# A change to a kernel

A Trainium2 kernel in raw Bass. Each change is traced through the code before it is run; then its result is given, and at the end why.

## The inputs

From the reference program:

~~~python
D_MODEL = 1024
BATCH = 1
SEQ = 256
DEPTH = 2
HEAD_DIM = 64
ROT_DIM = HEAD_DIM // 4
ROPE_THETA = 500000.0
NORM_EPS = 1e-6
NEG_INF = -1e30
Q_BLOCK = 128
NSA_HEADS = 8
NSA_GROUPS = 2
NSA_HPG = NSA_HEADS // NSA_GROUPS
CMP_LEN = 32
CMP_STRIDE = 16
CMP_HIDDEN = 256
SLC_LEN = 64
SLC_TOPN = 8
WINDOW = 256
SB_HEADS = 8
GLA_HEADS = 4
GLA_DK = 64
GLA_DV = 128
GLA_RANK = 16
GLA_TAU = 16.0
GLA_CHUNK = 64
FOX_HEADS = 8
BRANCH_WIDTH = 512
N_BRANCH = 4
D_FF = 4 * D_MODEL
NSA_QW = NSA_HEADS * HEAD_DIM
NSA_KVW = NSA_GROUPS * HEAD_DIM
SB_W = SB_HEADS * HEAD_DIM
FOX_W = FOX_HEADS * HEAD_DIM
SPLITS = (NSA_QW, NSA_KVW, NSA_KVW, NSA_KVW, NSA_KVW, NSA_KVW, NSA_KVW, NSA_HEADS * 3,
          SB_W, SB_W, SB_W,
          GLA_HEADS * GLA_DK, GLA_HEADS * GLA_DK, GLA_HEADS * GLA_DV, GLA_RANK, GLA_HEADS * GLA_DV,
          FOX_W, FOX_W, FOX_W, FOX_HEADS,
          N_BRANCH * D_MODEL)
D_IN = sum(SPLITS)
GRID_W = 64
CTX_LEN = 256
N_MIXERS = 2
GQA_HEADS = 16
def setup_inputs(seed=0):
    out = dict(first_inputs(seed))
    for name, value in second_inputs(seed + 1).items():
        if name != "x":
            out[name + "_2"] = value
    return out
def setup_inputs(seed=0):
    import zlib
    import numpy as np
    out = dict(_drawn_inputs(seed))
    spreads = {}
    factors = {'b_gate': 8.0,
     'nsa_cmp_pos_k': 8.0,
     'nsa_cmp_pos_v': 2.741,
     'gla_b_alpha': 3.336,
     'gla_norm': 6.631,
     'fox_b_f': 2.712,
     'norm_final': 2.959,
     'ctx_2': 3.538,
     'gqa_q_norm_2': 8.0,
     'gqa_k_norm_2': 8.0,
     'mla_q_norm_2': 8.0,
     'mla_kv_norm_2': 8.0}
    for name, (base, spread) in spreads.items():
        noise = np.random.default_rng([zlib.crc32(name.encode()), seed]).standard_normal(out[name].shape)
        drawn = base * np.exp(spread * noise) if base else spread * noise
        out[name] = jnp.asarray(drawn.astype(out[name].dtype))
    for name, factor in factors.items():
        out[name] = (out[name] * factor).astype(out[name].dtype)
    return out
~~~

## The kernel

This version passes the check below. Parts that the changes do not touch are left out, as marked.

~~~python
from contextlib import ExitStack
import numpy as np
import concourse.bass as bass
from concourse import mybir
F32, BF16, I32, U16 = mybir.dt.float32, mybir.dt.bfloat16, mybir.dt.int32, mybir.dt.uint16
F32R = mybir.dt.float32r
ACT = mybir.ActivationFunctionType
ALU = mybir.AluOpType
AX = mybir.AxisListType
P = 128
D, S, DEPTH = 1024, 256, 2
KD = D // P
TT = S // P
HD = 64
# ... lines 15 to 25 left out
HEADS, KV_HEADS = 16, 4
# ... lines 27 to 38 left out
SLOT = 528 * KD
N_SLOTS = 4
SPLIT_HALF = 2 * D
# ... lines 42 to 98 left out
    at, parts, n = {}, [], 0
    for name, a in tables.items():
        at[name] = (n, a.shape[1])
# ... lines 102 to 109 left out
        self.full = sem(label + "_full")
# ... lines 111 to 113 left out
    def claim(self, pe, name):
        i = self.order[name]
        assert i == self.filled, (name, i, self.filled)
        self.filled += 1
        if i >= self.n:
            pe.wait_ge(self.free_sems[i % self.n], i // self.n)
        return self.bank(name)
    def arrived(self, eng, name):
        eng.wait_ge(self.full, self.order[name] + 1)
        return self.bank(name)
    def taken(self, eng, *names):
        for name in names:
            i = self.order[name]
            eng.wait_ge(self.free_sems[i % self.n], i // self.n + 1)
    def free(self, name):
        return self.free_sems[self.order[name] % self.n]
class Weights:
    def __init__(self, sem, label, ring, slots, tiles, before={}):
        self.tiles, self.ring, self.slots, self.before = tiles, ring, slots, before
        self.order = {tile[0]: i for i, tile in enumerate(tiles)}
        self.loaded = [sem(f"{label}_loaded{s}") for s in range(N_SLOTS)]
        count, self.ready, held, self.last = [0] * N_SLOTS, [], {}, []
        for i, (_, _, _, sources, _) in enumerate(tiles):
            count[slots[i]] += 16 * len(sources)
            self.ready.append(count[slots[i]])
            self.last.append(held.get(slots[i]))
            held[slots[i]] = i
    def slot(self, i):
        _, k, n, _, _ = self.tiles[i]
        return self.ring[:, self.slots[i], 0:k * n].rearrange("p (k n) -> p k n", k=k)
    def load(self, sp, first=0, stop=None):
        for i, (name, _, _, sources, _) in list(enumerate(self.tiles))[first:stop]:
            if self.last[i] is not None:
                sp.wait_ge(*self.tiles[self.last[i]][4])
            if name in self.before:
                sp.wait_ge(*self.before[name])
            for part, src in sources:
                sp.dma_start(self.slot(i)[part], src).then_inc(self.loaded[self.slots[i]], 16)
    def arrived(self, pe, name):
        i = self.order[name]
        pe.wait_ge(self.loaded[self.slots[i]], self.ready[i])
        return self.slot(i)
class Split:
    def __init__(self, sem, label, weights, ring_low, buffers, parts, freed):
        self.weights, self.ring_low, self.buffers, self.freed, self.parts = weights, ring_low, buffers, freed, parts
        self.order = {part[0:2]: i for i, part in enumerate(parts)}
        self.high_made, self.cut = sem(label + "_high_made"), sem(label + "_cut")
    def part(self, i, low):
        name, _, axis, start, size = self.parts[i]
        at = self.weights.order[name]
        _, k, n, _, _ = self.weights.tiles[at]
        slot = self.weights.slots[at]
        slot = self.ring_low[slot][:, 0:k * n] if low else self.weights.ring[:, slot, 0:k * n]
        tile = slot.rearrange("p (k n) -> p k n", k=k)
        return tile[:, start:start + size, :] if axis == "k" else tile[:, :, start:start + size]
    def high(self, i):
        _, k, n = self.part(i, True).shape
        return self.buffers[i % len(self.buffers)][:, 0:k * n].rearrange("p (k n) -> p k n", k=k)
    def round_high(self, nc, pool, i):
        self.weights.arrived(pool, self.parts[i][0])
        if i >= len(self.buffers):
            pool.wait_ge(*self.freed[i - len(self.buffers)])
        nc.gpsimd.tensor_copy(self.high(i), self.part(i, False)).then_inc(self.high_made, 1)
    def make_low(self, nc, dve, *which):
        for i in which:
            if i < len(self.parts):
                dve.wait_ge(self.high_made, i + 1)
                nc.vector.tensor_tensor(self.part(i, True), self.part(i, False), self.high(i).bitcast(F32), ALU.subtract)\
                    .then_inc(self.cut, 1)
    def arrived(self, pe, name, which):
        i = self.order[name, which]
        pe.wait_ge(self.cut, i + 1)
        return self.high(i), self.part(i, True)
def product(nc, out, a, b, start, stop):
    nc.tensor.matmul(out, a[0], b[1], start=start, stop=False)
    nc.tensor.matmul(out, a[1], b[0], start=False, stop=False)
    return nc.tensor.matmul(out, a[0], b[0], start=False, stop=stop)
class Chain:
    def __init__(self, eng, sem):
        self.eng, self.sem, self.n = eng, sem, 0
# ... lines 194 to 198 left out
    def __init__(self, whole, at=0):
        self.whole, self.at = whole, at
    def take(self, *dims):
        n = int(np.prod(dims))
        part = self.whole[:, self.at:self.at + n]
        self.at += -(-n // 8) * 8
        assert self.at <= self.whole.shape[1], ("SBUF work space", self.at)
        if len(dims) == 1:
            return part
        names = "abcde"[:len(dims)]
        spec = f"p ({' '.join(names)}) -> p {' '.join(names)}"
        return part.rearrange(spec, **{c: d for c, d in zip(names, dims)})
def first_layer(nc, l, T, dram, out, sem, chip):
    x, consts, masks = chip["x"], chip["consts"], chip["masks"]
    cos, sin, silu_c = chip["cos"], chip["sin"], chip["silu_c"]
    work = Carver(chip["work"])
    cols = work.take(N_ROWS)
    w_alpha, fox_b = work.take(GLA_H * HD), work.take(8)
    hT = work.take(KD, S)
# ... lines 218 to 244 left out
    yT = work.take(4 * 4, S)
# ... lines 246 to 268 left out
    rounded = chip["rounded"]
# ... lines 270 to 274 left out
    hT_low = rounded("hT_low", after_hT - KD * S, KD, S)
# ... lines 276 to 296 left out
    NJ = len(jobs)
    PAIRS = NJ // 2
# ... lines 299 to 327 left out
    PROJ = Banks(sem, "proj", chip["psum"][0:2], proj_uses)
# ... lines 329 to 332 left out
    OT = Banks(sem, "out", chip["psum"][6:8],
               ["go0", "go1"] + [f"o_{k}{c}" for c in range(HALF_HEADS) for k in ("nsa", "fox", "sb")]
               + ["down2", "down3"])
    def done(name):
        return PROJ.full, PROJ.order[name] + 1
# ... lines 338 to 345 left out
        for at, n in enumerate(BRANCHES):
# ... lines 347 to 366 left out
    tiles = [*q_tiles, cmp_tile, in_tile("kwg", KS0 + 256, 280, "vwg"), in_tile("kvs", KS0, 256, "vs"),
# ... lines 368 to 388 left out
    W = Weights(sem, "w", chip["ring"], slots, tiles, {"up1": done("wo11")})
# ... lines 390 to 404 left out
    Y = Split(sem, "in", W, chip["ring_low"], chip["ring_high"], parts, freed)
    halves = [(f"up{i}", b, "n", 2 * P * b, 2 * P) for i in range(8) for b in range(2)]
    halves += [(f"down{i}", b, "k", 2 * b, 2) for i in range(8) for b in range(2)]
    X = Split(sem, "ff", W, chip["ring_low"], early_high + late_high, halves,
# ... lines 409 to 444 left out
    with nc.Block() as block:
        @block.sync
        def _(sp):
# ... lines 448 to 459 left out
            sp.wait_ge(*done("xT3"))
            sp.dma_start(wk1_sb, wk1).then_inc(wk1_in, 16)
            W.load(sp, 3, back_at)
            sp.wait_ge(*done("g31"))
# ... lines 464 to 467 left out
        def _(pe):
            def mm(out, lhsT, rhs, start, stop):
                return nc.tensor.matmul(out, lhsT, rhs, start=start, stop=stop)
# ... lines 471 to 473 left out
            def gemm_T(out, w, cols):
                for k in range(KD):
                    last = product(nc, out, [part[:, k, cols] for part in w], [part[:, k, :] for part in mixer_x],
                                   k == 0, k == KD - 1)
                return last
# ... lines 479 to 525 left out
            gemm_T(ps[:, 0:S], w, slice(0, P)).then_inc(PROJ.full, 1)
# ... lines 527 to 558 left out
            gemm_T(PROJ.claim(pe, "ga")[0:GLA_RANK, 0:S], Y.arrived(pe, "glag", 0), slice(0, GLA_RANK)).then_inc(PROJ.full, 1)
# ... lines 560 to 647 left out
            for t in range(TT):
# ... lines 649 to 654 left out
                last.then_inc(OT.full, 1)
# ... lines 656 to 711 left out
            def output(m):
# ... lines 713 to 732 left out
                if last_of:
                    last.then_inc(OT.full, 1)
# ... lines 735 to 743 left out
            def filler(i):
                w = Y.arrived(pe, f"gate{i // 4}", i % 4 // 2 * 256)
                ps = PROJ.claim(pe, f"g{i}")
                gemm_T(ps[:, 0:S], w, slice(i % 2 * P, i % 2 * P + P)).then_inc(PROJ.full, 1)
# ... lines 748 to 822 left out
            for i in range(8):
                for b in range(2):
                    w = X.arrived(pe, f"down{i}", b)
                    pe.wait_ge(hidden_ready, 2 * i + b + 1)
                    for k in range(2):
                        c = 4 * i + 2 * b + k
                        for t in range(TT):
                            for h in range(2):
                                last = product(nc, downs[2 * t + h][:, :], [part[:, c, t * P:(t + 1) * P] for part in (hidden_high, hidden_low)],
                                               [part[:, k, 512 * h:512 * h + 512] for part in w], c == 0, c == FFK - 1)
                                if c == FFK - 1:
                                    last.then_inc((SC, OT)[t].full, 1)
# ... lines 835 to 837 left out
        def _(act):
# ... lines 839 to 843 left out
            def take(name, out, in_=slice(None), **kw):
                ps = PROJ.arrived(act, name)
                copy(out, ps[:, in_], **kw).then_inc(PROJ.free(name), 1)
            def row_scale(ready):
# ... lines 848 to 851 left out
                f(rstd, stat, ACT.Sqrt, scale=1.0 / D, bias=eps).then_inc(rstd_ready, 1)
# ... lines 853 to 948 left out
            def filler(i):
# ... lines 950 to 952 left out
                if i in (2, 3):
# ... lines 954 to 957 left out
                    copy(yT[:, 8:12, t * P:(t + 1) * P], src, scale=cols[:, ROW_GLN:ROW_GLN + 1]).then_inc(PROJ.free(f"gyT{t}"), 1)
# ... lines 959 to 992 left out
            def output(m):
                kind, c, _ = jobs[2 * m]
                if kind != "slc":
# ... lines 996 to 999 left out
                    copy(yT[:, at + c, :], ps[:, 0:S]).then_inc(OT.free(f"o_{group}{c}"), 1)
# ... lines 1001 to 1017 left out
            copy(sb_high[:, :, :], yT[:, 4:8, :]).then_inc(y_rounded, 1)
# ... lines 1019 to 1036 left out
        def _(pool):
            for i in range(len(parts)):
                Y.round_high(nc, pool, i)
            pool.wait_ge(*done(f"br{BRANCHES[-1]}_{KD // 2 - 1}"))
            for i in range(2):
                X.round_high(nc, pool, i)
            pool.wait_ge(*done("wo11"))
# ... lines 1044 to 1046 left out
        def _(dve):
# ... lines 1048 to 1130 left out
            def prepare(n):
# ... lines 1132 to 1135 left out
                vec.tensor_tensor(d.rearrange("p (n j) -> p n j", j=2 * h), b,
                                  b[:, :, h - 1:h].to_broadcast([P, 512 // (2 * h), 2 * h]), ALU.subtract).then_inc(lv_diff, 1)
# ... lines 1138 to 1158 left out
            def cmp_scores(g):
# ... lines 1160 to 1165 left out
                vec.tensor_tensor(pc, pc, st.unsqueeze(3).to_broadcast([P, 4, TT, N_CMP]), ALU.subtract).then_inc(cmp_in, 1)
# ... lines 1167 to 1198 left out
            vec.scalar_tensor_tensor(log_f, fox_t, 0.0, log_f, ALU.min, ALU.subtract).then_inc(fox_ready, 1)
# ... lines 1200 to 1202 left out
            for t in range(TT):
# ... lines 1204 to 1209 left out
                last.then_inc(OT.free(f"go{t}"), 1)
# ... lines 1211 to 1233 left out
            def cut_y(n, c):
# ... lines 1235 to 1242 left out
                vec.tensor_tensor(y_low[:, part, :], yT[:, part, :], high.bitcast(F32), ALU.subtract).then_inc(y_cut, 1)
# ... lines 1244 to 1254 left out
            def cut_mixed(fc):
                part = slice(2 * fc, 2 * fc + 2)
                dve.wait_ge(mixed_rounded, fc + 1)
                vec.scalar_tensor_tensor(mixed_low[:, part, :], mixedT[:, part, :], 0.5, mixed_high[:, part, :].bitcast(F32),
                                         ALU.mult, ALU.subtract).then_inc(mixed_cut, 1)
            def add_out(h):
                for t in range(TT):
                    ps = PROJ.arrived(dve, f"wo{h}{t}")
                    part = x[:, t, 512 * h:512 * h + 512]
                    vec.tensor_tensor(part, part, ps[:, :], ALU.add).then_inc(PROJ.free(f"wo{h}{t}"), 1)
# ... lines 1265 to 1312 left out
    work = Carver(chip["work"])
# ... lines 1314 to 1317 left out
    angle, turns, part = work.take(S), work.take(S), work.take(S)
# ... lines 1319 to 1387 left out
def second_block(nc, T, dram, out, sem, chip):
    x, consts, mod, cols2 = chip["x"], chip["consts"], chip["mod"], chip["cols2"]
    work = Carver(chip["work"])
    xc = work.take(TT, D)
    hT = work.take(KD, 2 * S)
    gate_rows = work.take(2, D)
    ln_rows = work.take(2, D)
# ... lines 1395 to 1400 left out
    late = work.at
    gate_src = z.rearrange("p a b -> p (a b)").rearrange("p (k j) -> p k j", k=KD)
    grid_swap, grid_cos, grid_sin = grid[:, 0:P], grid[:, P:P + S], grid[:, P + S:P + 2 * S]
    g = Carver(chip["work"], late)
# ... lines 1405 to 1408 left out
    g_turn = g.take(4, 6, S)
    g_yT = g.take(KD, 2 * S)
    before = Carver(g_turn.rearrange("p a b c -> p (a b c)"))
    g_sq, g_rs, g_rot = before.take(2, 512), before.take(2, 512), before.take(S)
    g_prob = hT.rearrange("p k s -> p (k s)").rearrange("p (a b) -> p a b", a=8)
    g_turn = [g_turn[:, n] for n in range(4)]
    nf_row, nf_junk = (g_yT.rearrange("p a b -> p (a b)")[:, n * D:(n + 1) * D] for n in range(2))
    m = Carver(chip["work"], late)
    m_kT = m.take(HEADS, 2 * S)
    m_qT = m.take(HEADS, S)
    m_v = m.take(4, HEADS * HD)
    m_cq, m_ckv = m.take(3, S), m.take(2, 2 * S)
    early, spare = Carver(hT.rearrange("p a b -> p (a b)")), Carver(chip["work"], m.at - 7 * S)
# ... lines 1422 to 1426 left out
    m_sqkv = flat_xc[:, 0:4 * S].rearrange("p (c s) -> p c s", c=2)
    m_sqq = m_qT[:, 0:3, :]
# ... lines 1429 to 1435 stand in the diff
    hidden = Carver(chip["work"], at).take(KD, 2 * S)
    hidden_low, hidden_high = rounded("hidden_low2", at, KD, 2 * S), rounded("hidden_high2", at + KD * 2 * S, KD, 2 * S)
# ... lines 1438 to 1441 left out
        at = ((i * MOD_PARTS + part) * KD + k) * 2 + s
        return mod[:, at:at + 1]
    NT = [4, 2]
    UNITS = [3, 2]
    LAG = [3, 2]
    PAIRS = HEADS // 2
# ... lines 1448 to 1450 left out
    SPLIT_TILE = (0, NT[0] - 1)
# ... lines 1452 to 1456 left out
    for i in range(DEPTH):
        streams = NT[i] // TT
        if i == 0:
            proj += [f"{i}xT{t}{h}" for t in XT_ORDER[i] for h in range(2)]
            proj += ["0v0"] + gate_fills(0, "ga", 0) + ["0v1"] + gate_fills(0, "ga", 1)
# ... lines 1462 to 1464 left out
        else:
            proj += [f"1xT{t}{h}" for t in range(TT) for h in range(2)] + ["1cq0"] + gate_fills(1, "ga", 0) + ["1cq1"]
            proj += [f"1xT{t}{h}" for t in range(TT, 2 * TT) for h in range(2)] + ["1ckv0", "1ckv1", "1kpe"]
# ... lines 1468 to 1470 left out
        units = [(2 * c, u) for c in range(PAIRS) for u in range(UNITS[i])]
# ... lines 1472 to 1474 left out
        outs += [f"{i}o{c}" for c in range(PAIRS)] + [f"{i}wo{t}{h}" for t in range(NT[i]) for h in range(2)]
        proj += [f"{i}hT{t}{h}" for t in range(NT[i]) for h in range(2) if (i, t) != SPLIT_TILE]
        score += [f"{i}hT{t}{h}" for t in range(NT[i]) for h in range(2) if (i, t) == SPLIT_TILE]
# ... lines 1478 to 1487 left out
    PROJ = Banks(sem, "proj2", chip["psum"][0:2], proj)
    SC = Banks(sem, "score2", chip["psum"][2:4], score)
    PT = Banks(sem, "turn2", chip["psum"][4:6], turned)
    OT = Banks(sem, "out2", chip["psum"][6:8], outs)
    SCORE = (SC, PROJ)
    def down_banks(h, t):
        return ((SC, OT), (PT, PROJ))[h][t // 2]
# ... lines 1495 to 1498 left out
    def done(bank, name):
        return bank.full, bank.order[name] + 1
    def up_done(i, q, j, b):
        return done(PROJ, f"{i}up{q}_{(4 * j + 2 * b + 1) // UP_PER[i]}")
# ... lines 1503 to 1508 left out
    tiles = [("0kv", KD, kvw, [(whole, w_qkv[:, :, qw:qw + kvw])], done(PROJ, "0a1"))]
    tiles += [(f"0q{j}", KD, 512, [(whole, w_qkv[:, :, 512 * j:512 * j + 512])], done(PROJ, f"0a{4 * j + 5}"))
              for j in range(2)]
    for i in range(DEPTH):
        if i == 1:
            tiles += [("1cq", KD, Q_RANK, [(whole, w_in[:, :, 0:Q_RANK])], done(PROJ, "1cq1")),
                      ("1ckv", KD, KV_RANK + PE_DIM, [(whole, w_in[:, :, Q_RANK:])], done(PROJ, "1kpe")),
                      ("1ukv", 4, HEADS * HD, [((slice(None), 2 * e + k, slice(None)), w_ukv[k, e])
                                               for e in range(2) for k in range(2)], done(PROJ, "1v7"))]
            tiles += [(f"1uq{j}", 3, uq_half, [(whole, w_uq[:, :, uq_half * j:uq_half * (j + 1)])],
                       done(PROJ, f"1qf{4 * j + 3}")) for j in range(2)]
        w_o = chunked(dram[("gqa_w_o_2", "mla_w_o_2")[i]][0])
        w1, w2 = chunked(dram["mlp_w1_2"][i]), chunked(dram["mlp_w2_2"][i])
        last = NT[i] - 1
        tiles += [(f"{i}wo{h}", KD, 512, [(whole, w_o[:, :, 512 * h:512 * h + 512])], done(OT, f"{i}wo{last}{h}"))
                  for h in range(2)]
        for q in range(QUARTERS):
            for j in range(2):
                at = (2 * q + j) * 512
                tiles.append((f"{i}up{q}{j}", KD, 512, [(whole, w1[:, :, at:at + 512])], up_done(i, q, j, 1)))
                halves += [(f"{i}up{q}{j}", b, "n", 2 * P * b, 2 * P) for b in range(2)]
                freed += [up_done(i, q, j, b) for b in range(2)]
            for h in range(2):
                tiles.append((f"{i}down{q}{h}", KD, 512, [(whole, w2[:, KD * q:KD * q + KD, 512 * h:512 * h + 512])],
# ... lines 1533 to 1539 stand in the diff
    grid_in = sem("grid_in")
    ln_in = sem("ln_in")
    out_in = sem("out_done")
# ... lines 1543 to 1549 left out
    k_copied = sem("k_copied")
    max_ready = sem("max_ready2")
    prob_ready = sem("prob_ready2")
# ... lines 1553 to 1559 stand in the diff
    kpe_zero = sem("kpe_zero")
    act_self, dve_self = sem("act_self2"), sem("dve_self2")
    ln_order = [(i, j, t) for i in range(DEPTH) for j in range(2) for t in range(NT[i])]
    ln_count = {key: n + 1 for n, key in enumerate(ln_order)}
    gate_order = [(i, kind, s) for i in range(DEPTH) for kind in ("ga", "gm") for s in range(NT[i] // TT)]
# ... lines 1565 to 1567 left out
    cut_base = [0, NT[0]]
# ... lines 1569 to 1572 left out
    def buffers(i):
        return ((g_prob, g_turn, g_yT, 2 * S), (m_prob, m_turn, m_yT, S))[i]
# ... lines 1575 to 1581 left out
    with nc.Block() as block:
        @block.sync
        def _(sp):
            sp.dma_start(xc, dram["ctx_2"].rearrange("b (t p) d -> p (b t) d", p=P)).then_inc(ctx_in, 16)
            W.load(sp, 0, 1)
# ... lines 1587 to 1589 left out
            W.load(sp, 1)
# ... lines 1591 to 1595 left out
        def _(pe):
            def mm(o, lhsT, rhs, start, stop):
                return nc.tensor.matmul(o, lhsT, rhs, start=start, stop=stop)
# ... lines 1599 to 1604 left out
                        last = turn(ps[:, k * P:k * P + P], tok[t][:, (4 * h + k) * P:(4 * h + k + 1) * P])
                    last.then_inc(banks.full, 1)
            def turn_tiles(i, which):
# ... lines 1608 to 1614 stand in the diff
                    ps = PROJ.claim(pe, name)
                    for k in range(4):
                        last = turn(ps[:, k * P:k * P + P], gate_src[:, 4 * h + k, :])
                    last.then_inc(PROJ.full, 1)
            def gemm_T(o, w, cols, n=2 * S, chunks=KD, src=None):
                src = hT if src is None else src
                for k in range(chunks):
# ... lines 1622 to 1645 stand in the diff
                            .then_inc(SC.full, 1)
                    if n >= 2:
# ... lines 1648 to 1650 left out
            def mla_project():
                w = W.arrived(pe, "1cq")
                for j in range(2):
                    ps = PROJ.claim(pe, f"1cq{j}")
                    for b in range(2 - j):
                        c = 2 * j + b
                        last = gemm_T(ps[:, b * S:b * S + S], w, slice(c * P, c * P + P), S)
# ... lines 1658 to 1661 left out
                w = W.arrived(pe, "1ckv")
                for j in range(2):
                    gemm_T(PROJ.claim(pe, f"1ckv{j}")[:, :], w, slice(j * P, j * P + P)).then_inc(PROJ.full, 1)
                gemm_T(PROJ.claim(pe, "1kpe")[HD:MLA_QK, :], w, slice(KV_RANK, KV_RANK + PE_DIM)).then_inc(PROJ.full, 1)
# ... lines 1666 to 1680 left out
                w = W.arrived(pe, "1ukv")
                pe.wait_ge(normed, NORMED + 1)
                for j in range(8):
                    gemm_T(PROJ.claim(pe, f"1kn{j}")[:, :], w[:, 0:2], slice(j * P, j * P + P), chunks=2, src=m_ckv)\
# ... lines 1685 to 1705 left out
            def operands(i, h):
                if i == 0:
                    rows, kv = slice(h % 2 * HD, h % 2 * HD + HD), h // (HEADS // KV_HEADS)
                    return g_qT[rows, h // 2, :], g_kT[rows, kv, :], g_v[:, :, kv * HD:kv * HD + HD]
                return m_qT[0:MLA_QK, h, :], m_kT[0:MLA_QK, h, :], m_v[:, :, h * HD:h * HD + HD]
            def attention(i):
                prob, turned_p = buffers(i)[0:2]
                U = UNITS[i]
                for n in range(PAIRS * U + LAG[i] + 1):
# ... lines 1715 to 1729 left out
                    if LAG[i] <= n < PAIRS * U + LAG[i]:
# ... lines 1731 to 1739 left out
                    if n > LAG[i] and (n - LAG[i]) % U == 0:
                        c = (n - LAG[i]) // U - 1
                        PT.taken(pe, *[f"{i}t{h}_{u}" for u in range(U) for h in (2 * c, 2 * c + 1)])
                        ps = OT.claim(pe, f"{i}o{c}")
# ... lines 1744 to 1749 left out
                        last.then_inc(OT.full, 1)
            for i in range(DEPTH):
                yT, n_tok = buffers(i)[2:]
                turn_tiles(i, XT_ORDER[i] if i == 0 else XT_ORDER[i][0:TT])
                if i == 0:
                    gqa_project()
                    pe.wait_ge(k_copied, 8)
                else:
                    mla_project()
# ... lines 1759 to 1771 stand in the diff
                        turn_tile([f"{i}hT{t - 1}{h}" for h in range(2)], t - 1)
                per = UP_PER[i]
                src = [part[:, :, 0:n_tok] for part in (hT_high, hT_low)]
                def up_part(ps, n, cols):
                    w = X.arrived(pe, f"{i}up0{n // 4}", n // 2 % 2)
                    rows = slice(n % 2 * P, n % 2 * P + P)
                    for k in range(KD):
                        last = product(nc, ps[:, cols], [part[:, k, rows] for part in w],
# ... lines 1780 to 1782 left out
                if split:
                    pe.wait_ge(hT_cut, cut_base[i] + NT[i] - 1)
# ... lines 1785 to 1790 left out
                    turn_tile([f"{i}hT{t}{h}" for h in range(2)], t, SC)
                pe.wait_ge(hT_cut, cut_base[i] + NT[i])
                for q in range(QUARTERS):
                    for n in range(KD // per):
# ... lines 1795 to 1798 left out
                        for b in range(per):
# ... lines 1800 to 1802 left out
                            for k in range(KD):
                                last = product(nc, ps[:, b * n_tok:(b + 1) * n_tok], [part[:, k, cols] for part in w],
                                               [part[:, k, :] for part in src], k == 0, k == KD - 1)
                        last.then_inc(PROJ.full, 1)
                        for s in range(NT[i] // TT):
                            if q == 0 and n == GM_AT[s]:
                                turn_gate(i, "gm", s)
                    for h in range(2):
                        order = [(b, t) for b in range(2) for t in range(NT[i])]
# ... lines 1812 to 1826 left out
        def _(act):
# ... lines 1828 to 1831 left out
            def modulate(i, name, t, part, high=None, banks=PROJ):
                ps = banks.arrived(act, name)
                for k in range(4):
                    if high is not None:
                        f(high[:, k, t * P:t * P + P], ps[:, k * P:k * P + P], ACT.Identity,
                          scale=mod_col(i, part + 1, k, t // TT), bias=mod_col(i, part, k, t // TT))
                    last = f(hT[:, k, t * P:t * P + P], ps[:, k * P:k * P + P], ACT.Identity,
                             scale=mod_col(i, part + 1, k, t // TT), bias=mod_col(i, part, k, t // TT))
                last.then_inc(banks.free(name), 1)
# ... lines 1841 to 1893 left out
            def attention(i):
                prob, turned_p, yT = buffers(i)[0:3]
                U = UNITS[i]
                for n in range(PAIRS * U + LAG[i] + 1):
                    if n < PAIRS * U:
# ... lines 1899 to 1909 left out
                    if LAG[i] <= n < PAIRS * U + LAG[i]:
# ... lines 1911 to 1920 left out
                    if n > LAG[i] and (n - LAG[i]) % U == 0:
                        c = (n - LAG[i]) // U - 1
                        ps = OT.arrived(act, f"{i}o{c}")
                        copy(yT[:, c, :], ps[:, 0:yT.shape[2]]).then_inc(OT.free(f"{i}o{c}"), 1)
# ... lines 1925 to 1927 left out
            act.dma_start(nf_row, dram["norm_final"].partition_broadcast(P)).then_inc(gain_in, 16)
            for t in range(TT):
                link(f(nf_junk, x[:, t, :], ACT.Square, accum_out=nf_stat[:, t:t + 1]))
            f(nf_stat, nf_stat, ACT.Sqrt, scale=1.0 / D, bias=eps).then_inc(nf_scale, 1)
            act.wait_ge(mod_ready, 1)
# ... lines 1933 to 1939 stand in the diff
                attention(i)
                for t in range(NT[i] + 1):
                    if t < NT[i]:
                        ln_rstd(i, 0, t)
                    if t >= 1:
                        modulate(i, f"{i}hT{t - 1}0", t - 1, 3, hT_high, SC if (i, t - 1) == SPLIT_TILE else PROJ)
                per = UP_PER[i]
                for q in range(QUARTERS):
                    for n in range(KD // per):
# ... lines 1949 to 1955 left out
                        for s in range(NT[i] // TT):
                            if q == 0 and n == GM_AT[s]:
                                take_gate(i, "gm", s)
                for t in range(NT[i] - 1 if i == 0 else NT[i]):
                    ln_rstd(i, 1, t)
        @block.vector
        def _(dve):
# ... lines 1963 to 1973 left out
            def modulate(i, name, t, part, high=None, banks=PROJ):
                ps = banks.arrived(dve, name)
                for k in range(4):
                    if high is not None:
                        vec.tensor_scalar(high[:, 4 + k, t * P:t * P + P], ps[:, k * P:k * P + P],
                                          mod_col(i, part + 1, 4 + k, t // TT), mod_col(i, part, 4 + k, t // TT),
                                          ALU.mult, ALU.add)
                    last = vec.tensor_scalar(hT[:, 4 + k, t * P:t * P + P], ps[:, k * P:k * P + P],
                                             mod_col(i, part + 1, 4 + k, t // TT), mod_col(i, part, 4 + k, t // TT),
                                             ALU.mult, ALU.add)
                last.then_inc(banks.free(name), 1)
# ... lines 1985 to 1990 left out
            def layer_norm(i, j, t):
# ... lines 1992 to 1998 left out
                link(vec.scalar_tensor_tensor(xt, xt, ln_mv[:, t, 0:1], ln_rows[:, 0, :], ALU.subtract, ALU.mult))
# ... lines 2000 to 2008 left out
            def gqa_project():
                dve.wait_ge(first_in, 3 * 16)
                for n in range(NORMED + 1):
# ... lines 2012 to 2016 left out
                    if n >= 1:
                        raw = g_k[:, n - 1] if n < 3 else g_qT[:, n - 3]
                        dve.wait_ge(normed, n)
                        if n >= 2:
# ... lines 2021 to 2026 stand in the diff
                dve.wait_ge(rs_ready, NORMED + 1)
                for c in range(2):
# ... lines 2029 to 2054 left out
            def attention(i):
                prob, U = buffers(i)[0], UNITS[i]
                order = [(2 * c + e, u) for c in range(PAIRS) for u in range(U) for e in range(2)]
                for n in range(len(order) + 1):
# ... lines 2059 to 2068 left out
                    if n >= 1:
# ... lines 2070 to 2073 left out
                        link(vec.reciprocal(total[:, slot, 0:tiles_of], total[:, slot, 0:tiles_of]))
                        for t in range(tiles_of):
                            part = slice(0, 512) if u < 2 else slice(t * S, t * S + S)
# ... lines 2077 to 2082 stand in the diff
            scales = mod[:, :].rearrange("p (l m n) -> p l m n", l=2 * DEPTH, m=3)[:, :, 1, :]
            vec.tensor_scalar_add(scales, scales, 1.0).then_inc(mod_ready, 1)
            dve.wait_ge(mod_ready, 1)
# ... lines 2086 to 2090 left out
            for t in range(TT):
                vec.scalar_tensor_tensor(x[:, t, :], x[:, t, :], nf_stat[:, t:t + 1], nf_row, ALU.mult, ALU.mult)\
                    .then_inc(x_first, 1)
            for i in range(DEPTH):
                n_tok = buffers(i)[3]
                if i == 1:
                    widen(1, "ga", 0)
# ... lines 2098 to 2113 stand in the diff
                    if t < NT[i]:
                        for h in range(2):
                            residual(t, h, OT, f"{i}wo{t}{h}")
                        layer_norm(i, 0, t)
                    if t >= 1:
                        banks = SC if (i, t - 1) == SPLIT_TILE else PROJ
                        modulate(i, f"{i}hT{t - 1}1", t - 1, 3, hT_high, banks)
                        banks.taken(dve, f"{i}hT{t - 1}0", f"{i}hT{t - 1}1")
# ... lines 2122 to 2127 stand in the diff
                    for n in range(KD // per):
                        dve.wait_ge(hidden_squared, up_base[i] + (q * KD) // per + n + 1)
                        part = slice(n * per, (n + 1) * per)
                        vec.tensor_tensor(hidden_low[:, part, 0:n_tok], hidden[:, part, 0:n_tok],
                                          hidden_high[:, part, 0:n_tok].bitcast(F32), ALU.subtract).then_inc(hidden_ready, 1)
                        if q == 0 and n == GM_AT[0] and NT[i] > TT:
                            widen(i, "gm", 1)
                        if (n + 1) * per % 2 == 0:
                            make(8 * q + (n + 1) * per // 2 + 2)
                    if q == 0:
                        PROJ.taken(dve, *gate_fills(i, "gm", NT[i] // TT - 1))
                    for h in range(2):
                        make(8 * q + 4 + 2 * h + 3)
                        for t in range(NT[i]):
                            residual(t, h, down_banks(h, t), f"{i}down{q}{h}{t}", ALPHA if q == 0 else 1.0)
                            if q == QUARTERS - 1 and h == 1 and (i, t) != (0, NT[0] - 1):
                                layer_norm(i, 1, t)
# ... lines 2145 to 2150 stand in the diff
                    for half in range(2):
                        nc.gpsimd.tensor_copy(g_kT[half * HD:half * HD + HD, 2 * n + a, :], g_k[a * HD:a * HD + HD, n, :])\
                            .then_inc(k_copied, 1)
# ... lines 2154 to 2160 left out
            def highs(i, first, stop):
                if first == 0:
# ... lines 2163 to 2169 stand in the diff
            pool.wait_ge(kpe_ready, 1)
            for n in range(4):
                nc.gpsimd.tensor_copy(m_kT[HD:MLA_QK, 4 * n:4 * n + 4, :],
                                      m_kpe[HD:MLA_QK, :].unsqueeze(1).to_broadcast([PE_DIM, 4, 2 * S])).then_inc(k_copied, 1)
            highs(1, 0, 3)
            norm_rows(1, 1, ln_count[1, 0, NT[1] - 1])
            highs(1, 3, own)
def build(nc, T, dram, out):
    with ExitStack() as ctx:
# ... lines 2179 to 2181 left out
        def sem(name):
            names.append(name)
            return ctx.enter_context(nc.semaphore(f"{name}_{len(names)}"))
        n_f32 = dram["f32_tables"].shape[1]
        n_bf16 = dram["bf16_tables"].shape[1]
        chip = {"consts": sb("consts", [P, n_f32]), "masks": sb("masks", [P, n_bf16], BF16),
                }
        at = nc.sbuf_base
        chip["ring"] = sb("ring", [P, N_SLOTS, SLOT])
        chip["ring_low"] = [nc.alloc_sbuf_tensor_at(f"ring_low{n}", [P, SLOT], F32R, offset=at + 4 * n * SLOT)
# ... lines 2192 to 2197 stand in the diff
        cos, sin = sb("cos", [P, S]), sb("sin", [P, S])
        chip.update(x=x[:, :, :], cos=cos[:, :], sin=sin[:, :])
# ... lines 2200 to 2203 left out
        chip["work"] = sb("work", [P, WORK])
        def rounded(name, at, *dims):
            n = int(np.prod(dims))
            assert at + n <= WORK, (name, at, n)
            return nc.alloc_sbuf_tensor_at(name, [P, *dims], F32R, offset=work_base + 4 * at)
        chip["rounded"] = rounded
        chip["psum"] = [ctx.enter_context(nc.psum_tensor(f"bank{i}", [P, 512], F32)) for i in range(8)]
# ... lines 2211 to 2227 left out
def kernel(**inputs):
# ... lines 2229 to 2240 left out
    for name, a in arrays.items():
        dram[name] = nc.dram_tensor(name, a.shape, mybir.dt.from_np(a.dtype), kind="ExternalInput").ap()
# ... lines 2243 to 2246 left out
~~~

## The check

Each version is built for the chip and then run in the instruction-level simulator with its race detector on. The run must end, and the outputs must be finite and agree with the reference within bounds. A version can fail by a data race, a semaphore race, a deadlock, NaN or inf, wrong values, a read of memory that it has not written, or a refusal by the build. The simulator fills memory that was never written with NaN and refuses most reads of bytes that still belong to an earlier tile.

## Change 1, to the kernel above

~~~diff
--- before.py
+++ after.py
@@ -1429,7 +1429,10 @@
     m_rskv, m_rsq = z[:, 0], z[:, 1, 0:S]
     m_kpe, m_rot = gate_rows[:, 1, 0:512], gate_rows[:, 1, 512:1024]
     rounded = chip["rounded"]
-    half_high = [rounded(f"half_high{n}", late + n * SPLIT_HALF, SPLIT_HALF) for n in range(3)]
+    half_high = [rounded(f"half_high{n}", late + n * SPLIT_HALF, SPLIT_HALF) for n in (2, 0, 1)]
+    turn_high = [rounded(f"turn_high{n}", late + (5 + n) * SPLIT_HALF, SPLIT_HALF) for n in range(2)]
+    h_high = rounded("h_high", late + 7 * SPLIT_HALF, KD, 2 * S)
+    gy_high, gy_low = rounded("gy_high", late, KD, 2 * S), rounded("gy_low", late + 7 * SPLIT_HALF, KD, 2 * S)
     at = late + 3 * SPLIT_HALF
     hT_low, hT_high = rounded("hT_low2", TT * D, KD, 2 * S), rounded("hT_high2", at, KD, 2 * S)
     at += KD * 2 * S
@@ -1533,7 +1536,14 @@
                               done(down_banks(h, last), f"{i}down{q}{h}{last}")))
                 halves += [(f"{i}down{q}{h}", b, "k", 4 * b, 4) for b in range(2)]
                 freed += [(down_used, 8 * i + 2 * q + h + 1), done(down_banks(h, last), f"{i}down{q}{h}{last}")]
-    W = Weights(sem, "w2", chip["ring"], [n % N_SLOTS for n in range(len(tiles))], tiles)
+    W = Weights(sem, "w2", chip["ring"], [n % N_SLOTS for n in range(len(tiles))], tiles,
+                {"0wo0": done(PROJ, "0a9"), "0up01": done(OT, f"0wo{NT[0] - 1}1")})
+    qkv_parts = [("0kv", 256, "n", 256, 256), ("0kv", 0, "n", 0, 256)]
+    qkv_parts += [(f"0q{j}", 256 * b, "n", 256 * b, 256) for j in range(2) for b in range(2)]
+    Q = Split(sem, "qkv", W, chip["ring_low"], chip["ring_high"], qkv_parts,
+              [done(PROJ, name) for name in ("0v1", "0a1", "0a3", "0a5", "0a7", "0a9")])
+    O = Split(sem, "wo", W, chip["ring_low"], chip["ring_mid"] + turn_high,
+              [(f"0wo{h}", 4 * b, "k", 4 * b, 4) for h in range(2) for b in range(2)], [])
     X = Split(sem, "mlp", W, chip["ring_low"], half_high, halves, freed)
     ctx_in, gain_in = sem("ctx_in"), sem("gain_in")
     first_in = sem("first_in")
@@ -1553,7 +1563,8 @@
     var_ready = sem("var_ready")
     ln_scale = sem("ln_scale")
     x_ready = sem("x_ready")
-    hT_cut = sem("hT_cut2")
+    hT_cut, h_cut = sem("hT_cut2"), sem("h_cut")
+    gy_rounded, gy_cut = sem("gy_rounded"), sem("gy_cut")
     hidden_squared = sem("hidden_squared2")
     hidden_ready = sem("hidden_ready2")
     kpe_ready = sem("kpe_ready")
@@ -1608,7 +1619,8 @@
                 for t in which:
                     x_arrived(pe, i, t)
                     turn_tile([f"{i}xT{t}{h}" for h in range(2)], t)
-                PROJ.taken(pe, *[f"{i}xT{t}{h}" for t in which for h in range(2)])
+                if i == 1:
+                    PROJ.taken(pe, *[f"{i}xT{t}{h}" for t in which for h in range(2)])
             def turn_gate(i, kind, s):
                 pe.wait_ge(gate_wide, gate_count[i, kind, s])
                 for h, name in enumerate(gate_fills(i, kind, s)):
@@ -1622,24 +1634,29 @@
                     last = mm(o, w[:, k, cols], src[:, k, 0:n], k == 0, k == chunks - 1)
                 return last
             def gqa_project():
-                w = W.arrived(pe, "0kv")
+                w = Q.arrived(pe, "0kv", 256)
                 pe.wait_ge(first_in, 3 * 16)
                 kw = KV_HEADS * HD
+                source = (h_high, hT_low)
                 for j in range(2):
                     ps = PROJ.claim(pe, f"0v{j}")
                     for b in range(2):
+                        t = 2 * j + b
+                        pe.wait_ge(h_cut, t + 1)
                         for k in range(KD):
-                            t = 2 * j + b
-                            last = mm(ps[:, b * kw:(b + 1) * kw], hT[:, k, t * P:t * P + P], w[:, k, kw:2 * kw],
-                                      k == 0, k == KD - 1)
+                            last = product(nc, ps[:, b * kw:(b + 1) * kw], [part[:, k, t * P:t * P + P] for part in source],
+                                           [part[:, k, :] for part in w], k == 0, k == KD - 1)
                     last.then_inc(PROJ.full, 1)
                     turn_gate(0, "ga", j)
                 for n in range(NORMED + 2):
                     if n < NORMED:
-                        if n >= 2 and n % 4 == 2:
-                            w = W.arrived(pe, f"0q{n // 4}")
-                        c = n if n < 2 else (n - 2) % 4
-                        gemm_T(PROJ.claim(pe, f"0a{n}")[:, :], w, slice(c * P, c * P + P)).then_inc(PROJ.full, 1)
+                        if n % 2 == 0:
+                            w = Q.arrived(pe, "0kv", 0) if n == 0 else Q.arrived(pe, f"0q{(n - 2) // 4}", (n - 2) % 4 // 2 * 256)
+                        ps = PROJ.claim(pe, f"0a{n}")
+                        for k in range(KD):
+                            last = product(nc, ps[:, :], [part[:, k, n % 2 * P:n % 2 * P + P] for part in w],
+                                           [part[:, k, :] for part in source], k == 0, k == KD - 1)
+                        last.then_inc(PROJ.full, 1)
                     if 1 <= n <= NORMED:
                         PROJ.taken(pe, f"0a{n - 1}")
                         mm(SC.claim(pe, f"0ms{n - 1}")[:, :], K("head_mean"), g_sq[:, (n - 1) % 2], True, True)\
@@ -1759,13 +1776,21 @@
                     pe.wait_ge(k_copied, 12)
                 attention(i)
                 OT.taken(pe, f"{i}o{PAIRS - 2}", f"{i}o{PAIRS - 1}")
-                w = [W.arrived(pe, f"{i}wo{h}") for h in range(2)]
+                if i == 0:
+                    pe.wait_ge(gy_cut, PAIRS)
+                else:
+                    w = [W.arrived(pe, f"{i}wo{h}") for h in range(2)]
                 for t in range(NT[i] + 1):
                     if t < NT[i]:
                         for h in range(2):
                             ps = OT.claim(pe, f"{i}wo{t}{h}")
                             for c in range(KD):
-                                last = mm(ps[:, :], yT[:, c, t * P:t * P + P], w[h][:, c, :], c == 0, c == KD - 1)
+                                if i == 0:
+                                    wh = O.arrived(pe, f"0wo{h}", c // 4 * 4)
+                                    last = product(nc, ps[:, :], [part[:, c, t * P:t * P + P] for part in (gy_high, gy_low)],
+                                                   [part[:, c % 4, :] for part in wh], c == 0, c == KD - 1)
+                                else:
+                                    last = mm(ps[:, :], yT[:, c, t * P:t * P + P], w[h][:, c, :], c == 0, c == KD - 1)
                             last.then_inc(OT.full, 1)
                     if t >= 1 and (i, t - 1) != SPLIT_TILE:
                         pe.wait_ge(x_ready, ln_count[i, 0, t - 1])
@@ -1933,7 +1958,7 @@
             for i in range(DEPTH):
                 n_tok = buffers(i)[3]
                 for t in XT_ORDER[i] if i == 0 else XT_ORDER[i][0:TT]:
-                    modulate(i, f"{i}xT{t}0", t, 0)
+                    modulate(i, f"{i}xT{t}0", t, 0, h_high if i == 0 else None)
                 if i == 1:
                     ln_rstd(0, 1, NT[0] - 1)
                 (gqa_project, mla_project)[i]()
@@ -2021,6 +2046,8 @@
                             dve.wait_ge(roped, n - 1)
                         rotate(raw[:, 0:S], f"0rt{n - 1}", None, grid_sin, grid_cos, g_rot, lambda ps: ps[:, 0:S])\
                             .then_inc(roped, 1)
+                    if n in (1, 3, 5):
+                        Q.make_low(nc, dve, 3 + n // 2)
             def mla_project():
                 vec.memset(m_kpe[0:HD, :], 0.0).then_inc(kpe_zero, 1)
                 pe_rows = slice(HD, MLA_QK)
@@ -2077,6 +2104,8 @@
                             last = vec.tensor_scalar(prob[:, slot, part], prob[:, slot, part], total[:, slot, t:t + 1],
                                                      None, ALU.mult)
                         last.then_inc(prob_ready, 1)
+                    if i == 0 and n in (30, 38):
+                        O.make_low(nc, dve, (n - 30) // 8)
             every = mod[:, :].rearrange("p (n s) -> p n s", s=2)
             link(vec.tensor_tensor(every, every, cols2[:, ROW_ADA:ROW_ADA + DEPTH * MODC].unsqueeze(2)
                                    .to_broadcast([P, DEPTH * MODC, 2]), ALU.add))
@@ -2098,16 +2127,26 @@
                 for t in XT_ORDER[i]:
                     if i == 1 and t == TT:
                         layer_norm(0, 1, NT[0] - 1)
-                    modulate(i, f"{i}xT{t}1", t, 0)
+                    modulate(i, f"{i}xT{t}1", t, 0, h_high if i == 0 else None)
+                    if i == 0:
+                        PROJ.taken(dve, f"{i}xT{t}0", f"{i}xT{t}1")
+                        part = slice(t * P, (t + 1) * P)
+                        vec.tensor_tensor(hT_low[:, :, part], hT[:, :, part], h_high[:, :, part].bitcast(F32), ALU.subtract)\
+                            .then_inc(h_cut, 1)
+                        if t == 1:
+                            Q.make_low(nc, dve, 0)
                 if i == 0:
                     widen(0, "ga", 1)
+                    Q.make_low(nc, dve, 1, 2)
                 (gqa_project, mla_project)[i]()
                 attention(i)
                 own = len(halves) // DEPTH
                 def make(n):
                     if n < own:
                         X.make_low(nc, dve, own * i + n)
-                for n in range(3):
+                if i == 0:
+                    O.make_low(nc, dve, 2, 3)
+                for n in range(1 if i == 0 else 3):
                     make(n)
                 PROJ.taken(dve, *gate_fills(i, "ga", NT[i] // TT - 1))
                 for t in range(NT[i] + 1):
@@ -2122,6 +2161,9 @@
                         part = slice((t - 1) * P, t * P)
                         vec.tensor_tensor(hT_low[:, :, part], hT[:, :, part], hT_high[:, :, part].bitcast(F32), ALU.subtract)\
                             .then_inc(hT_cut, 1)
+                if i == 0:
+                    make(1)
+                    make(2)
                 widen(i, "gm", 0)
                 per = UP_PER[i]
                 for q in range(QUARTERS):
@@ -2145,6 +2187,8 @@
                         make(8 * q + 5 + 2 * h + 3)
         @block.gpsimd
         def _(pool):
+            for n in range(len(qkv_parts)):
+                Q.round_high(nc, pool, n)
             for n in range(2):
                 pool.wait_ge(roped, n + 1)
                 for a in range(2):
@@ -2163,7 +2207,20 @@
                     pool.wait_ge(*done(OT, f"{i}o{PAIRS - 1}"))
                 for n in range(first, stop):
                     X.round_high(nc, pool, own * i + n)
-            highs(0, 0, 3)
+            pool.wait_ge(*done(PROJ, "0a9"))
+            for n in range(2):
+                O.round_high(nc, pool, n)
+            for c in range(PAIRS):
+                OT.taken(pool, f"0o{c}")
+                nc.gpsimd.tensor_copy(gy_high[:, c, :], g_yT[:, c, :]).then_inc(gy_rounded, 1)
+                pool.wait_ge(gy_rounded, c + 1)
+                nc.gpsimd.tensor_tensor(gy_low[:, c, :], g_yT[:, c, :], gy_high[:, c, :].bitcast(F32), ALU.subtract)\
+                    .then_inc(gy_cut, 1)
+            for n in range(2, 4):
+                O.round_high(nc, pool, n)
+            highs(0, 0, 1)
+            pool.wait_ge(*done(OT, f"0wo{NT[0] - 1}1"))
+            highs(0, 1, 3)
             norm_rows(0, 1, ln_count[0, 0, NT[0] - 1])
             highs(0, 3, own)
             norm_rows(1, 0, ln_count[0, 1, NT[0] - 1])
@@ -2192,6 +2249,8 @@
                             for n in range(N_SLOTS)]
         chip["ring_high"] = [nc.alloc_sbuf_tensor_at(f"ring_high{n}", [P, SLOT // 2], F32R,
                                                      offset=at + 4 * (N_SLOTS - 1) * SLOT + 2 * n * SLOT) for n in range(2)]
+        chip["ring_mid"] = [nc.alloc_sbuf_tensor_at(f"ring_mid{n}", [P, SLOT // 2], F32R,
+                                                    offset=at + 4 * (N_SLOTS - 2) * SLOT + 2 * n * SLOT) for n in range(2)]
         at = nc.sbuf_base
         x = sb("x_sb", [P, TT, D])
         chip["hT_high"] = nc.alloc_sbuf_tensor_at("hT_high", [P, KD, S], F32R, offset=at)
~~~

### Trace

1. The diff, in its order:
- Buffers: `half_high` is permuted to offsets `late`+4096, +0, +2048. New are `turn_high` (+10240, +12288), `h_high` (+14336, 4096 wide), `gy_high` (+0, 4096 wide) and `gy_low` (+14336).
- `W` gains `before` waits for `0wo0` and `0up01`. Splits `Q` (six parts) and `O` (four parts) are new.
- Semaphores `h_cut`, `gy_rounded` and `gy_cut` are new.
- PE: the `PROJ.taken` after the turns stays only for layer 1. V, K and Q projections and layer 0's `wo` become three-matmul products.
- ACT and DVE: layer 0's first modulate also writes `h_high`. DVE cuts `hT_low`, and makes the lows of Q, O and X at new points.
- GpSimd: Q rounds come first, then O rounds and the `gy` pair, then `highs` in two pieces.
- `ring_mid` is two halves of ring slot 2.

2. Ring slots. The tiles run 0kv→0, 0q0→1, 0q1→2, 0wo0→3, 0wo1→0, 0up00→1, 0up01→2, 0down00→3. `ring_high` is slot 3 and `ring_mid` is slot 2. Does `0wo0` overwrite Q's highs? It waits `done(PROJ, "0a9")`, after the last Q product. Does `0up01` overwrite O's highs 0 and 1? It waits for `0wo31`. O's rounds into slot 2 follow the GpSimd wait on `0a9`, which is also 0q1's last reader.

3. Q's buffers. Part 2 waits for `0v1` (part 0's reader), part 3 for `0a1`, part 4 for `0a3`, part 5 for `0a5`. PE takes parts 1, 2, 3, 4, 5 at n = 0, 2, 4, 6, 8. DVE makes 0, then 1 and 2, then 3, 4, 5 at n = 1, 3, 5. GpSimd's part 5 needs only PE's `0a5`; PE waits for `k_copied` only after the projection. No cycle appears in these waits.

4. Does `h_cut >= t + 1` name the right tile, given that `XT_ORDER[0]` is unseen? In the order 0,1,2,3 it is exact. In the order 2,3,0,1, `h_cut >= 1` can be met by tile 2, but PE first takes `Q.arrived(pe, "0kv", 256)`, and DVE makes that part only after tile 1's cut. Both plausible orders close. The cut follows `PROJ.taken(dve, ...)` of both halves, so ACT's four rows of `h_high` are complete too.

5. The layout of `g`. `g_turn` has 4·6·256 = 6144 elements, and `g_yT` follows it with 4096. Lines 1405 to 1408 are left out, but the named operands give their likely sizes: Q 8·512 = 4096, K transposed 4·512 = 2048, K 1024, V 1024, together 8192. Then `g_turn` is +8192 to +14336 and `g_yT` is +14336 to +18432. The end agrees with `hidden_high2`, which ends at +10240+8192 = +18432. So `gy_low` is an in-place cut of `g_yT`, and `h_high` occupies the whole of `g_yT`.

6. Later users of those bytes. `turn_high` is in `g_turn`, and O rounds 2 and 3 come after `OT.taken(pool, "0o7")`, so the PV matmuls are finished. `gy_high` row c covers +512c; if Q stands first in `g`, its scores are finished when `0o{c}` is taken. The first `half_high` at +4096 is written after `0o7`. The other two share `gy_high`'s bytes and wait for `0wo31`. `hT_high` is +6144 to +10240 and misses `turn_high`. `hidden` starts at +10240 and is written after an up product, which PE issues after all `wo`.

7. Can PE's early up work deadlock now that DVE makes only X part 0 before the residual loop? `up_part` for n = 0, 1 needs part 0; n = 2 would need part 1, made after the loop. PROJ has two banks and `n_tok` = 512 fills one each, so two outputs can stand open. The loop bound is left out; two outputs need part 0 alone.

8. Earlier users of `g_yT`. The line `nf_row, nf_junk = (g_yT.rearrange(...)[:, n * D:(n + 1) * D] for n in range(2))` puts `nf_row` in `g_yT` elements 0 to 1023, which are rows k = 0 and 1 of 512 columns. `h_high` has the same start and shape. ACT's `f(high[:, k, t * P:t * P + P], ...)` at k = 0, 1 therefore writes into `nf_row`. Before this change layer 0's modulate wrote only `hT`, and `g_yT` was first written in attention.

9. Who still reads `nf_row` then? DVE runs, for t = 0 and 1, `vec.scalar_tensor_tensor(x[:, t, :], x[:, t, :], nf_stat[:, t:t + 1], nf_row, ...)` with `x_first` +1 each. These follow `mod_ready` on DVE. ACT runs `act.wait_ge(mod_ready, 1)` and then goes straight into `modulate(i, f"{i}xT{t}0", t, 0, h_high ...)`, whose only wait is `PROJ.arrived`. The sole path from DVE's reads to ACT's write is therefore PE's `x_arrived(pe, i, t)` ahead of the turn.

10. With context tiles first (the context DMA is the block's first load), tile 2 comes from `xc`, whose arrival is `ctx_in` and not `x_first`. ACT then writes `h_high[:, 0, 256:384]`, elements 256 to 383 of `nf_row`, possibly while DVE's t = 0 read is pending. That is an unordered write after read, and can put wrong gains into x.

11. With x tiles first, a wait of `x_first >= 1` for tile 0 covers only the first DVE read. ACT's write to `h_high[:, 0, 0:128]` is elements 0 to 127 of `nf_row`, and the t = 1 read of them is unordered. A wait of both counts before the first turned tile would close it. The body of `x_arrived` is left out, but its argument t and the per-tile increment point to a per-tile wait. DVE's own `high` writes come later on its queue and concern rows 4 to 7. `nf_junk` was written by ACT itself and is linked.

12. Could `nf_scale` or `gain_in` order it? Both are raised before DVE's reads, so neither reports their end. The Trainium skill's overview page says engines run in parallel and synchronise only through semaphores, so ACT's queue gives no order against DVE's.

13. Remaining places. O's lows 0 and 1 at n = 30 and 38 need GpSimd rounds that depend on `0a9`, earlier k copies and the `0wo0` load, among others. Lows 2 and 3 need the `gy` loop, which needs PE, ACT and DVE's attention work, and that stands ahead of these lows on DVE's queue. `gy_low` waits for `gy_rounded` before the subtraction, which covers the GpSimd core warning. Both GpSimd operands are in SBUF.

14. Weighing. Slots, split buffers and semaphore counts close. The overlap of `h_high` with `nf_row` does not close on any printed wait, and it races under a context-first order or a per-tile wait. The unseen `x_arrived` could still save it. The forecast is a data race between ACT's first `h_high` writes and DVE's read of `nf_row`.

Verdict before the run: it fails with a data race (chance of passing: 32 in 100).

### Result

The version failed with a data race.

~~~text
RaceCondition: Single-core race (core 0)
WRITE(h_high_7499) without proper synchronization with prior op READ(work) which is DVE instruction #898, but this WRITE is only synchronized with DVE instructions through #897.
Prior Instruction I-13840 : DVE TensorScalarPtr out=[dt.float32@x_sb_set+1024:[[2048, 128], [1, 1024]]] in=[dt.float32@x_sb_set+1024:[[2048, 128], [1, 1024]], dt.float32@cos_set+97:[[256, 128], [1, 1]], dt.float32@work_set+26240:[[30336, 128], [1, 1024]]] op0=AluOpType.mult reverse0=False op1=AluOpType.mult reverse1=False apply_transpose=False is_tensor_scalar_addr=False is_scalar_tensor_tensor=True is_tensor_tensor_scan=False negate_second_output=False  update:S[x_first_103]++1
Current Instruction I-12792 : ACT Activation wait:S[proj2_full_73]>=1 out=[dt.float32r@h_high_7499_set:[[4096, 128], [1, 128]]] in=[dt.float32@bank0_set:[[512, 128], [1, 128]], dt.float32@mod_set:[[192, 128], [1, 1]], dt.float32@mod_set+16:[[192, 128], [1, 1]], 0] func=ActivationFunctionType.Identity 
~~~

## Trying a fix

Step 11 found it. The current instruction, ACT's Identity after `proj2_full` 1, writes 128 elements of `h_high` row 0; the prior, DVE #898, is the t = 1 read (`x_sb`+1024) of `nf_row`. ACT is ordered through #897 only, so it has to wait for `x_first` 2.

~~~diff
--- before.py
+++ after.py
@@ -1956,4 +1956,5 @@
             f(nf_stat, nf_stat, ACT.Sqrt, scale=1.0 / D, bias=eps).then_inc(nf_scale, 1)
             act.wait_ge(mod_ready, 1)
+            act.wait_ge(x_first, TT)
             for i in range(DEPTH):
                 n_tok = buffers(i)[3]
~~~

`x_first` rises once per DVE multiply, so `TT` = 2 reports both reads of `nf_row` before ACT's first `h_high` write. DVE's two multiplies stand together and need only ACT's statistics, raised earlier, so no cycle appears. DVE's own highs go to rows 4 to 7. The remaining risk is a second fault in the reused areas, above all the unseen layout under `gy_high`, or an unseen loop bound for the early up parts. Chance of passing: 77 in 100.

The patched version failed with a data race.

~~~text
RaceCondition: Serialization hazard (Pool instruction with Q7 core 4 writing SBUF partitions 64-79 then Pool instruction with Q7 core 0 writing SBUF partitions 64-79): the earlier instruction is Pool instruction #182 and engine Pool is only synchronized with Pool instructions through #180 when the current instruction issues; two Q7 cores both reading, or both writing, the same 16 SBUF partitions at the same time can corrupt data and hang the Pool engine (seen on trn2 hardware). Make the Pool engine wait for the earlier instruction's completion before it issues the current one.
Earlier instruction:
I-15410 :  PL TensorCopy wait:S[proj2_full_73]>=20 out=[dt.float32r@ring_high1_54_set:[[2112, 128], [1, 2048]]] in=[dt.float32@ring_set+8704:[[16896, 128], [512, 8], [1, 256]]]  update:S[qkv_high_made_90]++1
Current instruction:
[cut]
~~~

### A second try, on top of the first

The first fault is gone; one that it hid shows. Pool #182 is `Q`'s last round: `ring_set`+8704 is slot 2 plus 256, and `proj2_full` 20 is `0a5` after 8 turns, 6 V and gate outputs and 6 projections. It starts at partition 0, so core 4 writes 64-79. The current instruction is cut; likely it is the first K copy with `half` = 1, whose output starts at 64, giving core 0 those partitions. The change put the rounds before the copies, and `roped` does not report the last of them. Pool must wait for `high_made` 6. The change repeats the slip behind the copies: `0a9` precedes PE's `k_copied` wait, so `O`'s full-width rounds can meet the last copy. Pool needs `k_copied` 2·2·2 = 8 there.

~~~diff
--- before.py
+++ after.py
@@ -2191,4 +2191,5 @@
             for n in range(len(qkv_parts)):
                 Q.round_high(nc, pool, n)
+            pool.wait_ge(Q.high_made, len(qkv_parts))
             for n in range(2):
                 pool.wait_ge(roped, n + 1)
@@ -2209,4 +2210,5 @@
                 for n in range(first, stop):
                     X.round_high(nc, pool, own * i + n)
+            pool.wait_ge(k_copied, 8)
             pool.wait_ge(*done(PROJ, "0a9"))
             for n in range(2):
~~~

Both waits name counts that Pool's own earlier instructions reach, so they add no cycle. The first separates the six full-width rounds from the K copies, the second separates the eight copies from `O`'s rounds. The later rounds and the `gy` pair all start at partition 0 and keep the same cores. The K copies among themselves use cores 0 to 3 on either half without overlap. What remains is the unseen layout under `gy_high` and the left-out loop bounds. Chance of passing: 77 in 100.

The patched version passed the check.

The run confirms that the three waits together remove both reported faults; the patched version was not run on a chip. They cure both without undoing part of the change. ACT's tile 0 modulate gives up its overlap with DVE's t = 1 multiply. No message reported a fault between the last K copies and `O`'s rounds, and no run tested the `k_copied` wait alone, so the need for it is read from the code. The second message's current instruction was cut; that it is the first K copy with `half` = 1 is inferred from the printed Pool code, where only such copies write from partition 64 so early. The first forecast's "need only ACT's statistics" is false: the multiplies also read `nf_row`, which a DMA fills. The V and gate count of 6 rests partly on left-out lines.

## Why change 1 failed

An engine may write bytes under a second name only when that write is ordered after every earlier read and write of them under the first name. The message and the code give this rule. In the passing kernel the first modulate wrote only `hT`, and apart from `nf_row` and `nf_junk` the bytes of `g_yT` were first written in attention, after every tile had been turned. The Trainium skill's overview page calls unsynchronised access by two engines a real hazard, so a chip can read wrong gains (not run).

The second fault has a rule of its own, which its message states: two Q7 cores may not both write, or both read, the same 16 partitions at once, and Pool's queue order does not prevent it. The cores are counted from the operand's start partition, so a full-width instruction and one that starts at 64 use different cores on partitions 64 to 79. In the passing kernel the K copies came before any second-block split round, and those rounds waited for `0o7`. PE issues that product after its wait for `k_copied` 8, so the copies had finished.

The trace in hindsight. The forecast was right for the first fault, and steps 8, 9 and 11 decided it. Step 11 named the exact pair.

Step 5's layout rested on sizes guessed for left-out lines; the reported overlap supports it, and 26240 + 4096 = 30336 equals the printed width of `work`. Steps 9 and 11 rested on the unseen body of `x_arrived`; the message settles that the wait covers DVE only through #897. Step 10's context-first order did not occur, since tile 0 was turned first. Step 7's loop bound stayed a guess.

The trace missed the second fault. Step 13 applied the core warning to `gy_low` after `gy_rounded`, where both instructions start at partition 0, and did not compare the K copies with the full-width rounds on either side. Step 14 closed the slots, split buffers and semaphore counts; the patched version changes none of them and passes.

To carry over. When a change gives an early phase a new buffer carved at a raw offset, list every alias of those bytes that is still live then. Check that the writer is ordered after the last access to the shared bytes through each alias, not just after the reader of its own tile. When it also moves Pool instructions, compare the start partitions of those that no wait orders. Have Pool wait for the earlier one's completion where different cores both read or both write the same 16 partitions, or where one core uses bytes that another wrote.
